# A change to a kernel

A Trainium2 kernel in raw Bass. Each change is traced through the code before it is run; then its result is given, and at the end why.

## The inputs

From the reference program:

~~~python
D_MODEL = 1024
BATCH = 1
SEQ = 256
DEPTH = 1
ATT_HEADS = 8
ATT_KV_HEADS = 2
ATT_HEAD_DIM = 64
ATT_GROUP = ATT_HEADS // ATT_KV_HEADS
WINDOW = 128
BLOCK = 128
ML_HEADS = 4
ML_HEAD_DIM = 128
ML_CHUNK = 64
CONV_WIDTH = 4
MEM_LEN = 256
X_HEADS = 4
X_HEAD_DIM = 128
N_GROUPS = 4
EXPERTS_PER_GROUP = 8
N_EXPERTS = N_GROUPS * EXPERTS_PER_GROUP
TOP_K = 2
D_EXPERT = 512
MOE_BLOCK = 128
EPS = 1e-6
ATT_Q = ATT_HEADS * ATT_HEAD_DIM
ATT_KV = ATT_KV_HEADS * ATT_HEAD_DIM
ML_W = ML_HEADS * ML_HEAD_DIM
MIX_WIDTH = ATT_Q + ML_W
IN_SPLITS = [ATT_Q, ATT_KV, ATT_KV, 2 * ML_W, ML_W, ML_W, 2 * ML_HEADS]
IN_COLS = sum(IN_SPLITS)
IN_OFFSETS = [int(v) for v in np.cumsum(IN_SPLITS)[:-1]]
DEPTH_2 = 2
N_MIXERS = 4
D_FF = 2816
REL_BUCKETS = 32
REL_MAX_DIST = 2048
REL_HEADS = 8
A_HEADS = 8
A_HEAD_DIM = D_MODEL // A_HEADS
IDX_HEADS = 8
IDX_DIM = 64
TOPK_MAX = 256
Q_BLOCK = 128
A_IN = 3 * D_MODEL + IDX_HEADS * IDX_DIM + IDX_DIM + IDX_HEADS
B_CHUNK = 128
B_GROUPS = 8
def setup_inputs(seed=0):
    out = dict(first_inputs(seed))
    for name, value in second_inputs(seed + 1).items():
        if name != "x":
            out[name + "_2"] = value
    return out
def setup_inputs(seed=0):
    import zlib
    import numpy as np
    out = dict(_drawn_inputs(seed))
    spreads = {}
    factors = {'norm_cross': 8.0,
     'norm_mem': 4.162,
     'b_router_group': 16.131,
     'b_router_expert': 4.452,
     'b_b_in_2': 4.06,
     'b_ln_g_2': 3.416,
     'b_ln_b_2': 8.0,
     'norm_ffn': 3.106,
     'b_b_sp_2': 3.334}
    for name, (base, spread) in spreads.items():
        noise = np.random.default_rng([zlib.crc32(name.encode()), seed]).standard_normal(out[name].shape)
        drawn = base * np.exp(spread * noise) if base else spread * noise
        out[name] = __import__('jax').numpy.asarray(drawn.astype(out[name].dtype))
    for name, factor in factors.items():
        out[name] = (out[name] * factor).astype(out[name].dtype)
    return out
~~~

## The kernel

This version passes the check below. Parts that the changes do not touch are left out, as marked.

~~~python
import itertools
import numpy as np
import concourse.bass as bass
from concourse import mybir
from contextlib import ExitStack
F32 = mybir.dt.float32
F32R = mybir.dt.float32r
I32 = mybir.dt.int32
ALU = mybir.AluOpType
ACT = mybir.ActivationFunctionType
AX = mybir.AxisListType
NEG = -1.0e30
# ... lines 13 to 15 left out
SPLIT = 3
PART = 2048
# ... lines 18 to 25 left out
GAIN = {"convb": 0, "convw": 8, "ffn": 40}
T = range(2)
# ... lines 28 to 60 left out
    def up(self, name):
        assert name not in self.now, name
        self.n += self.step
        self.now[name] = self.n
        return self.sem, self.step
    def at(self, name):
        assert not self.known or name in self.known, name
        return self.sem, self.known.get(name, self.step)
# ... lines 69 to 72 left out
def weight_parts():
    parts, stage = [], {}
    def cols(name, at, c0, c1):
        for k in (0, 4):
            parts.append((4, c1 - c0, [(name, at, 128 * k, c0, c1)]))
# ... lines 78 to 83 left out
    def ffn(name, i, j):
# ... lines 85 to 89 left out
    def joined(name, at, spans):
        for k in (0, 4):
            parts.append((4, sum(c1 - c0 for c0, c1 in spans), [(name, at, 128 * k, c0, c1) for c0, c1 in spans]))
# ... lines 93 to 109 left out
    stage["moe"] = len(parts)
    def both(kind, j, blocks):
        stage[kind, j] = (len(parts), len(parts) + 1)
        for r, c in blocks:
            parts.append((4, 1024, [("w_e_" + kind, (0, 2 * j + x), r, c, c + 512) for x in T]))
    rows, columns = ((0, 0), (512, 0)), ((0, 0), (0, 512))
    for j in PAIRS:
        both("gate", j, rows)
        if j:
            both("down", j - 1, columns)
        both("up", j, rows)
    both("down", 15, columns)
    ffn("f0", 0, 0)
# ... lines 123 to 131 left out
    ffn("f1", 0, 1)
    ffn("f2", 1, 0)
# ... lines 134 to 141 left out
    ffn("f3", 1, 1)
    stage["end"] = len(parts)
    return parts, stage
def packed_weights(inputs):
    out = []
    for nk, w, blocks in weight_parts()[0]:
        x = np.concatenate([inputs[name][at][r0:r0 + 128 * nk, c0:c1] for name, at, r0, c0, c1 in blocks], 1)
# ... lines 149 to 151 left out
    buffer, left, after, extra = {}, {}, {}, {}
# ... lines 153 to 159 left out
        after[j] = None
# ... lines 161 to 164 left out
PLACES = {"ua": ((5672, 4096),), "ub": ((38472, 4096),), "uc": ((42568, 4096),), "ud": ((46664, 4096),),
          "ue": ((9768, 4096),), "uf": ((13864, 2048), (50760, 2048)), "ug": ((20008, 4096),), "uh": ((24104, 4096),),
          "ui": ((28200, 4096),), "uj": ((15912, 4096),)}
OPEN = tuple(PLACES)
FILL = (("uf", 0), ("uc", 1), ("ua", 0), ("ua", 1), ("ub", 1), ("ub", 0), ("ue", 0), ("ug", 0), ("uh", 1), ("uc", 0),
        ("ud", 0), ("ud", 1), ("ue", 1), ("uf", 1), ("ug", 1), ("ui", 0), ("uh", 0), ("ui", 1), ("uj", 0), ("uj", 1))
SPLITS, LAST = ("ug", "uh", "ui"), ("ub", "ud", "uj")
STEADY = tuple(n for n in OPEN if n not in SPLITS)
RINGS = {"w0": "ua", "w1": "ua", "w2": "ue", "w3": "ue", "w4": "uf"}
def expert_places(first, n):
    at, oldest = {}, list(OPEN)
    for x in range(n):
        some = OPEN if x < n - 20 else STEADY if x < n - len(LAST) else LAST
        at[first + x] = next(p for p in oldest if p in some)
        oldest.remove(at[first + x])
        oldest.append(at[first + x])
    return at, sorted(RINGS, key=lambda p: (oldest.index(RINGS[p]), p))
# ... lines 182 to 188 stand in the diff
        self.nc, self.a, self.out = nc, a, out
        self.base = -(-nc.sbuf_base // 32) * 32
        self.signals, self.counts = {}, counts
# ... lines 192 to 194 left out
        self.first, self.memory, self.cross, self.moe, self.f0, self.A, self.f1, self.f2, self.B, self.f3, self.end = [
            Stage(make, n) for n in STAGES]
        self.rest = Stage(make, "rest")
        self.w_hi, self.w_lo, self.w_used = make("w_hi"), make("w_lo"), make("w_used")
        self.d = {n: make("d_" + n, 16) for n in LANDINGS}
        self.parts, self.at = weight_parts()
        first, f0 = self.at["moe"], self.at["f0"]
# ... lines 202 to 212 left out
        self.halved = [self.at["up", 15][1], *self.at["down", 15]]
        self.part_at = [0] + list(itertools.accumulate(128 * nk * w for nk, w, _ in self.parts))
        split = [i for i in range(len(self.parts)) if i not in self.expert]
        self.buffer, self.left, self.after, self.extra = split_plan(split, self.at["a_out"])
        for x in range(SPLIT):
            self.left[f0 + x] = max(i for i in self.expert if place[i] in SPLITS)
        at = self.place
# ... lines 220 to 225 left out
        self.ring = at("ring", 5672, RING, PART)
        self.XT = (at("XTh", 15912, 8, 256, dtype=F32R), at("XTl", 17960, 8, 256, dtype=F32R))
        self.wh = at("wh", 20008, SPLIT, PART, dtype=F32R)
        self.wl = at("wl", 26152, SPLIT, PART, dtype=F32R)
        self.PS = ctx.enter_context(nc.psum_tensor("PS", [128, 4096], F32))
        self.xn_d = nc.dram_tensor("xn_d", (256, 1024), F32, kind="Internal").ap()
        self.y_d = nc.dram_tensor("y_d", (512, 1024), F32, kind="Internal").ap()
        self.toep = nc.dram_tensor("toep", (8, 128, 512), F32, kind="Internal").ap()
        self.ident, self.iota, self.ones = [self.const(n) for n in ("ident", "iota", "ones")]
        late = self.cst[:, CONST_AT["eye"][0]:CONST_AT["eye"][0] + LATE_W]
        self.late, self.places, self.before, self.slot = late, late[:, 0:256], late[:, 256:288], late[:, 288:296]
# ... lines 237 to 253 left out
        here = self.here
        self.MT = (here("MTh", 0, 8, 256, dtype=F32R), here("MTl", 2048, 8, 256, dtype=F32R))
# ... lines 256 to 280 left out
        self.W0 = here("W0", 0, PART)
        self.xsm = here("xsm", 0, 2, 1024)
        self.PT = [here(f"PT{x}", 256 * x, 256, dtype=F32R) for x in T]
        self.sg, self.hr_ = here("sg", 512, 512), here("hrows", 1024, 512)
# ... lines 285 to 291 stand in the diff
        self.lists2 = at("ints2", 4976, 64, dtype=I32)
# ... lines 293 to 302 stand in the diff
        self.gseat = here("gseat", 20864, 32)
        self.rseat, self.most = self.gseat[:, 16:32], self.ints[:, 64:65]
        self.upper_r = at("upper_r", 4136, 2, 256, dtype=F32R)
# ... lines 306 to 308 left out
        self.od = at("od", 19496, 2, 4, 32, dtype=F32R)
# ... lines 310 to 313 left out
        self.hT = (here("hTh", 2048, 22, 256, dtype=F32R), here("hTl", 7680, 22, 256, dtype=F32R))
# ... lines 315 to 325 left out
        self.ident_r = here("ident_r", 14976, 128, dtype=F32R)
        self.mk = (here("mk0", 15104, 128, dtype=F32R), here("mk1", 15232, 256, dtype=F32R))
        self.more_a = (here("more_ah", 6144, PART, dtype=F32R), here("more_al", 8192, PART, dtype=F32R))
        self.uT, self.vv = here("uT", 0, 24, 256), here("vv", 6144, 6, 2, 512)
        self.yT = (here("yTh", 6144, 24, 256, dtype=F32R), here("yTl", 0, 24, 256, dtype=F32R))
# ... lines 331 to 336 left out
    def place(self, name, o, *dims, dtype=F32):
        n = int(np.prod(dims))
        assert self.base + 4 * (o + n) <= self.nc.sbuf_usable_end, name
        return self.nc.alloc_sbuf_tensor_at(name, [128, *dims], dtype, offset=self.base + 4 * o).ap()
    def here(self, name, o, *dims, dtype=F32):
        return self.place(name, A0 + o, *dims, dtype=dtype)
# ... lines 343 to 349 left out
    def bank(self, b, n=512, o=0):
        return self.PS[:, b * 512 + o:b * 512 + o + n]
    def gate_bank(self, m, h, c, t):
        return 4 + 2 * t + c % 2 if m is self.f0 else 4 - h + 2 * (c % 2) + t
    def col(self, name, k=0, n=1):
        o = GAIN[name] + k
        return self.gcol[:, o:o + n]
    def raw(self, i):
        n, p = self.parts[i][0] * self.parts[i][1], self.lands[i]
        return self.ring[:, int(p[1]), 0:n]
    def unit_half(self, i, h):
        own = self.units[self.lands[i]]
# ... lines 362 to 367 stand in the diff
    def part_in(self, i):
        return self.a["wt"][self.part_at[i]:self.part_at[i + 1]].rearrange("(p n) -> p n", p=128)
    def pieces(self, i):
        n, b = self.parts[i][0] * self.parts[i][1], self.buffer[i]
        both = (self.wh[:, b, :], self.wl[:, b, :]) if b < SPLIT else self.more_a
        return [x[:, 0:n] for x in both]
# ... lines 374 to 377 left out
def opened(k, place, h):
    m, c, co = k.first, k.cross, k.at["co"]
    return {"ua": ((k.w_lo.at(co - 2),), (k.w_lo.at(co - 1),)), "ub": ((m.s.at("hq1"),), (c.pe.at("xt1.1"), c.s.at("sq1"))),
            "uc": ((c.pe.at("qt1"),), (m.pe.at("ht1"), m.v.at("kc3"))), "ud": ((c.pe.at("sc1.1"),), (c.pe.at("pt1"),)),
            "ue": ((k.w_lo.at(co),), (k.w_lo.at(co + 1),)), "uf": ((k.w_lo.at(co - 3),), (c.pe.at("o1"),)),
            "ug": ((k.w_used.at(co - 1),), (k.w_used.at(co),)), "uh": ((k.w_used.at(co + 1),), (k.w_used.at(co - 1),)),
            "ui": ((k.w_used.at(co),), (k.w_used.at(co + 1),)),
# ... lines 385 to 390 stand in the diff
        for ready in opened(k, place, h):
            sp.wait_ge(*ready)
        load_half(sp, k, i, h, k.landing(i).up((i, int((place, 1 - h) in FILL[0:FILL.index((place, h))]))))
def load_part(sp, k, i):
    if i >= len(k.parts):
        return
# ... lines 397 to 403 stand in the diff
            for h in T:
                load_half(sp, k, i, h, k.landing(i).up((i, h)))
        else:
            sp.dma_start(k.units[k.lands[i]][0], k.part_in(i)).then_inc(*k.landing(i).up((i, 1)))
# ... lines 408 to 410 left out
    if i == k.at["f0"]:
        for x in T:
            sp.dma_start(k.raw(i)[:, HALVES[x]], k.part_in(i)[:, HALVES[x]]).then_inc(
                *(k.landing(i).up(i) if x else k.d["halff"].up(i)))
        return
    sp.dma_start(k.raw(i), k.part_in(i)).then_inc(*k.landing(i).up(i))
def split_hi(s, k, i):
# ... lines 418 to 421 left out
    s.wait_ge(*k.landing(i).at(i))
    s.activation(k.pieces(i)[0], k.raw(i), ACT.Copy).then_inc(*k.w_hi.up(i))
# ... lines 424 to 429 left out
HALVES = (slice(0, 1024), slice(1024, 2048))
def split_half_hi(s, k, i, x):
    s.wait_ge(*(k.landing(i).at(i) if x else k.d[f"half{i}"].at(i)))
    s.activation(k.pieces(i)[0][:, HALVES[x]], k.raw(i)[:, HALVES[x]], ACT.Copy).then_inc(
# ... lines 434 to 443 left out
def rows_of(pe, o, xt, kx, t, w, kw, c0, c1, first, final):
    return three(pe, o, [x[:, kx, 128 * t:128 * t + 128] for x in xt], [x[:, kw, c0:c1] for x in w], first, final)
# ... lines 446 to 448 left out
def add_rows(v, k, m, name, t, nn, b, scale=None):
    xv = k.X[:, t, 512 * nn:512 * nn + 512]
    if scale is None:
        v.tensor_tensor(xv, k.bank(b), xv, ALU.add).then_inc(*m.v.up(name))
    else:
        v.scalar_tensor_tensor(xv, k.bank(b), scale, xv, ALU.mult, ALU.add).then_inc(*m.v.up(name))
def entry_bank(h, t, nn):
    return h + 2 * t + nn if isinstance(h, int) else h[2 * t + nn]
def enter_half(pe, k, m, t, nn, h, xg=None):
# ... lines 458 to 461 left out
        mm = pe.transpose(k.bank(entry_bank(h, t, nn), 128, 128 * j), src[:, t, o:o + 128], k.ident)
    mm.then_inc(*m.pe.up(f"xt{t}.{nn}"))
def enter_tensor(pe, k, m, t, h, xg=None):
    for nn in T:
        enter_half(pe, k, m, t, nn, h, xg)
def enter_gain(v, k, m, t, nn, ready, landed=None, gain=None, xg=None, x=None):
# ... lines 468 to 473 left out
def enter_high(s, k, m, t, h, xt=None, halves=T):
    for nn in halves:
        s.wait_ge(*m.pe.at(f"xt{t}.{nn}"))
        s.activation((k.XT if xt is None else xt)[0][:, 4 * nn:4 * nn + 4, 128 * t:128 * t + 128],
                     k.bank(entry_bank(h, t, nn)).rearrange("p (k i) -> p k i", k=4), ACT.Copy).then_inc(
# ... lines 479 to 482 left out
def plain_half(pe, k, t, nn):
    pe.wait_ge(*k.cross.v.at(f"xx{t}.{nn}"))
    for j in range(4):
        o = 512 * nn + 128 * j
        mm = pe.transpose(k.bank(2 * t + nn, 128, 128 * j), k.X[:, t, o:o + 128], k.ident)
    mm.then_inc(*k.moe.pe.up(f"xt{t}.{nn}"))
def plain_copy(s, k, t, nn):
    s.wait_ge(*k.moe.pe.at(f"xt{t}.{nn}"))
    s.activation(k.xcol[:, 4 * nn:4 * nn + 4, 128 * t:128 * t + 128],
                 k.bank(2 * t + nn).rearrange("p (k i) -> p k i", k=4), ACT.Copy).then_inc(*k.moe.s.up(f"xc{t}.{nn}"))
def moe_squares(s, k, t):
    s.wait_ge(*k.cross.v.at(f"xx{t}.1"))
    s.activation(k.sqm, k.X[:, t, :], ACT.Square, accum_out=k.ss[:, t:t + 1]).then_inc(*k.moe.s.up(f"sq{t}"))
# ... lines 496 to 500 left out
    for nn in halves:
# ... lines 502 to 557 left out
def tail_vector(v, k, m, i, h, nxt, scale=None):
    for t in T:
        for nn in T:
            v.wait_ge(*(k.w_used.at(i) if (t, nn) == (1, 1) else m.pe.at(f"d{t}.{nn}")))
            add_rows(v, k, m, f"x{t}.{nn}", t, nn, h + 2 * t + nn, scale)
# ... lines 563 to 578 left out
def end_rows(v, k, t, c0, c1, name):
    v.wait_ge(*k.end.g.at(f"rs{t}"))
    v.tensor_scalar(k.xg_[:, t, c0:c1], k.xg_[:, t, c0:c1], k.rstd[:, t:t + 1], None, ALU.mult).then_inc(
# ... lines 582 to 592 left out
def rows_part(pe, k, i, xt, p, nparts, jobs):
    pe.wait_ge(*k.w_lo.at(i))
    w = k.weights(i)
    for b, t, c0, c1 in jobs:
        for j in range(4):
            kk = 4 * p + j
            edge = kk == 0, kk == 4 * nparts - 1
            if t is None:
                mm = cols_of(pe, k, b, xt, kk, w, j, c0, c1, *edge)
            else:
                mm = rows_of(pe, k.bank(b, c1 - c0), xt, kk, t, w, j, c0, c1, *edge)
    mm.then_inc(*k.w_used.up(i))
def columns_part(pe, k, m, i, p, xt, banks, name, past, some=range(4)):
    pe.wait_ge(*k.w_lo.at(i))
    w = k.weights(i)
    for c in some:
# ... lines 609 to 615 left out
        elif p:
# ... lines 617 to 626 left out
        pe.matmul(k.bank(b, 128), lhsT=left, rhs=right, start=True, stop=True)
def first_tensor(pe, k):
    m, PS, bank, XT, MT, M = k.first, k.PS, k.bank, k.XT, k.MT, k.memory
# ... lines 630 to 661 left out
        mm = pe.matmul(bank(3, 128, 128 * t), lhsT=k.ones, rhs=k.diag[:, t, :], start=True, stop=True)
# ... lines 663 to 677 left out
        mm = pe.transpose(bank(3, 8, 256 + 8 * t), k.gT[0:8, 128 * t:128 * t + 128], k.ident[0:8, 0:8])
# ... lines 679 to 712 left out
        mm = pe.matmul(bank(7, 128, 128 * t), lhsT=k.ones, rhs=k.diagm[:, t, :], start=True, stop=True)
# ... lines 714 to 733 left out
        mm = pe.matmul(PS[0:4, 3584:3840], lhsT=nlf[:, j, :], rhs=k.upper[:, j, :], start=False, stop=j == 1)
# ... lines 735 to 742 left out
        mm = pe.matmul(PS[:, 2048 + 256 * h:2304 + 256 * h], lhsT=k.sel[:, 128 * h:128 * h + 128], rhs=k.crow,
                       start=True, stop=True)
# ... lines 745 to 757 left out
        mm = pe.matmul(PS[:, 256 * h:256 * h + 256], lhsT=k.cv[:, h, 128:256], rhs=k.cv[:, 4 + h, :], start=True,
                       stop=True)
# ... lines 760 to 790 left out
    def out(p, t, nn, k0):
# ... lines 792 to 798 left out
        elif k0:
# ... lines 800 to 818 left out
    c = k.cross
# ... lines 820 to 822 left out
    def query(p, t):
# ... lines 824 to 832 left out
        elif p:
# ... lines 834 to 883 left out
        for nn in T:
# ... lines 885 to 897 left out
    for nn in T:
        plain_half(pe, k, 0, nn)
    last(1, 1)
def first_vector(v, k):
    m, PS, bank, XT, M, c = k.first, k.PS, k.bank, k.XT, k.memory, k.cross
# ... lines 903 to 906 left out
        for nn in T:
# ... lines 908 to 931 left out
        for nn in T:
# ... lines 933 to 1164 left out
    v.tensor_tensor(k.wrg, k.wr, wide(k.col("ffn", 0, 8), 8, 36), ALU.mult).then_inc(*k.moe.v.up("wrg"))
# ... lines 1166 to 1168 left out
    for t in T:
        for nn in T:
            v.wait_ge(*(k.w_used.at(i + 1) if t and nn else c.pe.at(f"d{t}.{nn}")))
            add_rows(v, k, c, f"xx{t}.{nn}", t, nn, 4 + 2 * t + nn)
        enter_mean(v, k, k.moe, t)
def first_scalar(s, k):
    m, PS, bank, a, XT, M, c = k.first, k.PS, k.bank, k.a, k.XT, k.memory, k.cross
# ... lines 1176 to 1192 left out
    s.activation(k.frow, PS[0:8, 3072:3584], ACT.Copy).then_inc(*m.s.up("frow"))
    split_hi(s, k, k.after[i + 1])
    for t in T:
        s.wait_ge(*m.g.at(f"rs{t}"))
        s.wait_ge(*k.w_used.at(i + 1))
        s.activation(k.vm[:, t, :], bank(4 + t), ACT.Copy, scale=k.rstd[:, t:t + 1]).then_inc(*m.s.up(f"vm{t}"))
# ... lines 1199 to 1207 left out
    s.activation(ga3, ga3, ACT.Exp, scale=-1.0).then_inc(*m.s.up("gexp"))
# ... lines 1209 to 1221 left out
    def turned(t, b, n0):
        s.wait_ge(*m.pe.at(f"pt{t}.{n0}"))
        s.activation(k.pT[:, n0:n0 + 8, :].rearrange("p a b -> p (a b)"), PS[:, 512 * b:512 * b + 1024],
                     ACT.Copy).then_inc(*m.s.up(f"pT{t}.{n0}"))
# ... lines 1226 to 1235 left out
    s.activation(k.crow, PS[0:4, 3584:3840], ACT.Copy).then_inc(*m.s.up("crow"))
# ... lines 1237 to 1243 left out
    for t in T:
        s.activation(k.om[:, t, :], bank(2 + t), ACT.Tanh, scale=k.rh[:, t:t + 1]).then_inc(*m.s.up(f"th{t}"))
# ... lines 1246 to 1248 left out
    for t in T:
# ... lines 1250 to 1254 left out
        s.activation(e4, e4, ACT.Exp, scale=-1.0).then_inc(*m.s.up(f"em{t}"))
    split_hi(s, k, k.after[i + 12])
    for n in range(3):
        s.wait_ge(*m.pe.at(f"st{n}"))
        s.activation(k.pT[:, 4 * n:4 * n + 4, :].rearrange("p a b -> p (a b)"), bank(TURNED[n]), ACT.Copy).then_inc(
            *m.s.up(f"sT{n}"))
    s.wait_ge(*M.g.at("rs1"))
    for t in T:
        s.activation(k.vc[:, t, :], bank(2 + t), ACT.Copy, scale=k.rstdm[:, t:t + 1]).then_inc(*m.s.up(f"vc{t}"))
    split_hi(s, k, k.after[i + 13])
    split_hi(s, k, k.after[i + 14])
    for t in T:
        s.wait_ge(*m.pe.at(f"at{t}"))
        s.activation(XT[0][:, 0:4, 128 * t:128 * t + 128], bank(2 + t).rearrange("p (k i) -> p k i", k=4),
                     ACT.Copy).then_inc(*m.s.up(f"ah{t}"))
# ... lines 1270 to 1278 left out
    for t in T:
        s.wait_ge(*m.pe.at(f"ht{t}"))
        s.activation(XT[0][:, 4:8, 128 * t:128 * t + 128], bank(2 + t).rearrange("p (k i) -> p k i", k=4),
                     ACT.Copy).then_inc(*m.s.up(f"hh{t}"))
# ... lines 1283 to 1289 left out
    def row(t):
        s.wait_ge(*(k.w_used.at(i + 1) if t else c.pe.at("q0")))
        s.activation(k.qrow[:, t, :], bank(t), ACT.Copy).then_inc(*c.s.up(f"q{t}"))
# ... lines 1293 to 1295 left out
    s.activation(k.upper_r, k.upper, ACT.Copy).then_inc(*k.moe.s.up("upper"))
    row(1)
    for t in T:
        for h in range(4):
# ... lines 1300 to 1302 left out
            s.activation(k.Lc[:, t, h, :], PS[:, o:o + 256], ACT.Exp, bias=k.mx[:, 4 * t + h:4 * t + h + 1],
                         scale=k.r128[:, t:t + 1], accum_out=k.dn[:, 8 + 4 * t + h:9 + 4 * t + h]).then_inc(
                *c.s.up(f"ex{t}.{h}"))
    def high(t):
        s.wait_ge(*c.pe.at(f"o{t}"))
        s.activation(XT[0][:, 0:4, 128 * t:128 * t + 128], bank(t).rearrange("p (h s) -> p h s", h=4),
                     ACT.Copy).then_inc(*c.s.up(f"oh{t}"))
    high(0)
    s.wait_ge(*c.pe.at("pt1"))
    s.activation(k.pcT[:, 1].rearrange("p a b -> p (a b)"), PS[:, 3072:4096], ACT.Copy).then_inc(*c.s.up("pT1"))
    high(1)
    moe_squares(s, k, 0)
    for nn in T:
        plain_copy(s, k, 0, nn)
def first_gpsimd(g, k):
    m, a, M, c = k.first, k.a, k.memory, k.cross
    g.dma_start(k.rtab[0:32, :], a["rel_table_2"]).then_inc(*k.d["rel"].up("rtab"))
    g.dma_start(k.hot, a["hot"][0:32]).then_inc(*k.d["rel"].up("hot"))
    g.wait_ge(*k.landing(1).at(1))
# ... lines 1322 to 1353 left out
def first_sync(sp, k):
# ... lines 1355 to 1357 left out
    for i in T:
        for x in T:
            sp.dma_start(k.raw(i)[:, HALVES[x]], k.part_in(i)[:, HALVES[x]]).then_inc(
                *(k.landing(i).up(i) if x else k.d[f"half{i}"].up(i)))
# ... lines 1362 to 1370 left out
    for i in range(5, k.at["moe"]):
        load_part(sp, k, i)
def moe_tensor(pe, k):
    m, bank = k.moe, k.bank
# ... lines 1375 to 1390 left out
    pe.wait_ge(*k.cross.v.at("xx1.1"))
    for t, nn in ((1, 0), (1, 1), (0, 1), (0, 0)):
# ... lines 1393 to 1398 left out
    pe.wait_ge(*m.v.at("both"))
    for t, j in ((0, 0), (1, 0), (1, 1)):
        mm = pe.matmul(bank(0, 32, 32 * t), lhsT=k.upper_r[:, j, 128 * t:128 * t + 128], rhs=k.both[:, j, :],
                       start=False, stop=(t, j) == (1, 1))
    mm.then_inc(*m.pe.up("ranks"))
    for j in range(2):
        mm = pe.matmul(bank(1, 32), lhsT=k.upper_r[:, 0, 128:256], rhs=k.both[:, j, :], start=j == 0, stop=j == 1)
# ... lines 1406 to 1408 left out
def tokens_in(pe, k, j):
    m, H = k.moe, k.H0 if j == 0 else k.H
# ... lines 1411 to 1419 left out
def seats_tensor(pe, k):
    m = k.moe
    pe.wait_ge(*m.v.at("Rk"))
    pe.wait_ge(*m.v.at("odp"))
    for q in range(4):
        mm = pe.matmul(k.bank(2, 16), lhsT=k.Rk[:, q, :], rhs=k.odp[:, q, :], start=q == 0, stop=q == 3)
    mm.then_inc(*m.pe.up("slots"))
    pe.wait_ge(*m.v.at("odr1"))
    pe.wait_ge(*m.v.at("odg"))
    for q in range(4):
        mm = pe.matmul(k.bank(3, 32), lhsT=k.Rk[:, q, :].bitcast(F32), rhs=k.odg[:, q, :], start=q == 0, stop=q == 3)
    mm.then_inc(*m.pe.up("gates"))
def slots_tensor(pe, k, m, od, p=""):
    pe.wait_ge(*m.v.at(p + "Rk"))
    out = k.bank(2, 2 * od.shape[3]).rearrange("p (n x) -> p n x", n=2)
    for q in range(4):
        mm = pe.matmul(out, lhsT=k.rest_Rk[:, q, :], rhs=od[:, q], start=q == 0, stop=q == 3)
    mm.then_inc(*m.pe.up(p + "slots"))
def experts_tensor(pe, k):
    m, bank = k.moe, k.bank
# ... lines 1440 to 1444 left out
    def some(i, h, b, left, first, final):
        for n in (2 * h, 2 * h + 1):
            for x in T:
                o = slice(64 * x, 64 * x + 64)
# ... lines 1449 to 1451 left out
    def product(i, b, left, first, final):
        if i in k.halved:
            pe.wait_ge(*k.d[f"end{k.halved.index(i)}"].at(i))
            some(i, 0, b, left, first, final)
            pe.wait_ge(*k.landing(i).at((i, 1)))
        else:
            pe.wait_ge(*k.landing(i).at((i, 1)))
# ... lines 1459 to 1465 stand in the diff
        for x, ready in ((0, m.s.at(f"yh{j}.{nn}")), (1, m.v.at(f"yl{j}.{nn}"))):
# ... lines 1467 to 1477 stand in the diff
            pe.wait_ge(*m.s.at(f"si{j - 1}"))
        wide_part("gate", j, 0, 0)
        if j:
# ... lines 1481 to 1483 left out
            seats_tensor(pe, k)
        wide_part("gate", j, 1, 0)
        if j:
# ... lines 1487 to 1499 stand in the diff
            tokens_in(pe, k, j + 1)
        wide_part("up", j, 1, 1)
    f, i = k.f0, k.at["f0"]
    def rows(t, k0, k1):
        for kk in range(k0, k1):
            mm = rows_of(pe, bank(k.gate_bank(f, 0, 0, t)), k.XT, kk, t, k.weights(i + kk // 4), kk % 4, 0, 512, kk == 0,
# ... lines 1506 to 1513 stand in the diff
    pe.wait_ge(*m.v.at("PT15"))
    down(15, 0)
    d = k.at["down", 15][1]
    pe.wait_ge(*k.d["end2"].at(d))
    some(d, 0, 3, k.hT_, True, True)
    combine(15, 0)
    pe.wait_ge(*k.landing(d).at((d, 1)))
# ... lines 1521 to 1524 left out
    combine(15, 1)
# ... lines 1526 to 1542 left out
def moe_vector(v, k):
    m, bank = k.moe, k.bank
    st, wk = k.st, k.wk
    v.wait_ge(*k.d["late"].at("late"))
    for t in T:
        v.wait_ge(*m.g.at(f"rs{t}"))
        v.wait_ge(*m.pe.at(("lg0", "lg")[t]))
        v.scalar_tensor_tensor(k.rt[:, t, :], bank(5 - t, 36), k.rstd[:, t:t + 1], k.brout, ALU.mult,
                               ALU.add).then_inc(*m.v.up(f"rt{t}"))
    g1, e1, g2, idx = st[:, 0:2], st[:, 2:4], st[:, 4:6], st[:, 6:8]
    gl = k.rt[:, :, 0:4]
    oh, ex = wk[:, 0, :, 0:4], k.gx
    el, o1, o2 = wk[:, 1, :, :], wk[:, 2, :, :], wk[:, 3, :, :]
    def first_hit(p, ready, vals, n, hit, best, mark=ALU.is_equal):
        io, before = [x[:, 0:n].unsqueeze(1).broadcast_to([128, 2, n]) for x in (k.iota, k.before)]
# ... lines 1558 to 1570 left out
    r4 = k.rt[:, :, 4:36].rearrange("p t (g x) -> p t g x", g=4)
# ... lines 1572 to 1575 left out
    first_hit("top", "eb", el, 32, o1, g1)
    v.wait_ge(*m.v.at("top"))
    v.scalar_tensor_tensor(el, o1, NEG, el, ALU.mult, ALU.add).then_inc(*m.v.up("el2"))
    first_hit("sec", "el2", el, 32, o2, e1)
    v.wait_ge(*m.v.at("sec"))
    v.tensor_tensor(k.both, o1, o2, ALU.add).then_inc(*m.v.up("both"))
# ... lines 1582 to 1591 left out
    for t in T:
        v.tensor_scalar(k.H0[:, t, :], k.ranks, k.rk0[:, t:t + 1], None, ALU.is_equal).then_inc(*m.v.up(f"Ha0.{t}"))
    for t in T:
        v.wait_ge(*m.v.at(f"Ha0.{t}"))
        v.scalar_tensor_tensor(k.H0[:, t, :], k.ranks, k.rk0[:, 2 + t:3 + t], k.H0[:, t, :], ALU.is_equal,
                               ALU.add).then_inc(*m.v.up(f"H0.{t}"))
# ... lines 1598 to 1600 left out
    v.tensor_tensor(k.odp, k.o12p, wide(k.slot[:, 4:8], 4, 16), ALU.mult).then_inc(*m.v.up("odp"))
# ... lines 1602 to 1612 left out
    v.tensor_tensor(k.odg[:, :, 0:16], k.o12p, wide(k.st[:, 0:4], 4, 16), ALU.mult).then_inc(*m.v.up("odg"))
    for q in T:
        v.tensor_tensor(k.odg[:, 2 * q:2 * q + 2, 16:32], k.o12p[:, 2 * q:2 * q + 2], wide(k.rstd, 2, 16),
# ... lines 1616 to 1623 left out
    n = lists.shape[1]
    v.tensor_scalar(k.none[:, 0:n], k.bank(2, n), 0.0, float(NONE), ALU.is_equal, ALU.mult).then_inc(*m.v.up(p + "none"))
    v.wait_ge(*m.v.at(p + "none"))
    v.scalar_tensor_tensor(lists, k.bank(2, n), -1.0, k.none[:, 0:n], ALU.add, ALU.add).then_inc(*m.v.up(p + "lists"))
# ... lines 1628 to 1638 stand in the diff
    if j > 1:
        v.wait_ge(*m.pe.at(f"xt{j - 1}.1g"))
    for t in T:
        v.tensor_scalar(k.H[:, t, :], k.Rk[:, t, :].bitcast(F32), k.o12p[:, t, j:j + 1], None, ALU.mult).then_inc(
            *m.v.up(f"Ha{j}.{t}"))
    for t in T:
        v.wait_ge(*m.v.at(f"Ha{j}.{t}"))
        v.scalar_tensor_tensor(k.H[:, t, :], k.Rk[:, 2 + t, :].bitcast(F32), k.o12p[:, 2 + t, j:j + 1], k.H[:, t, :],
                               ALU.mult, ALU.add).then_inc(*m.v.up(f"H{j}.{t}"))
def experts_vector(v, k):
# ... lines 1649 to 1660 stand in the diff
    v.wait_ge(*m.pe.at("gates"))
    v.tensor_copy(k.gseat, k.bank(3, 32)).then_inc(*m.v.up("gseat"))
    v.wait_ge(*m.v.at("lists"))
    v.wait_ge(*m.v.at("gseat"))
    for j in PAIRS:
        places(j)
# ... lines 1667 to 1676 stand in the diff
            v.wait_ge(*m.pe.at(f"ht{j - 1}"))
        v.scalar_tensor_tensor(k.hr_, bank(1), k.rseat[:, j:j + 1], k.sg, ALU.mult, ALU.mult).then_inc(*m.v.up(f"pr{j}"))
        if j == 15:
            v.wait_ge(*k.d["gf"].at("gf"))
# ... lines 1681 to 1683 left out
    def entered(t, nn):
        o = slice(512 * nn, 512 * nn + 512)
# ... lines 1686 to 1707 left out
def gates_vector(v, k):
    m = k.moe
# ... lines 1710 to 1722 left out
def moe_scalar(s, k):
    m, PS = k.moe, k.PS
# ... lines 1725 to 1733 left out
    seats_first(s, k, 0)
def experts_scalar(s, k):
    m, bank = k.moe, k.bank
# ... lines 1737 to 1745 stand in the diff
        if j:
            s.wait_ge(*k.w_used.at(k.at["down", j - 1][1]))
        s.activation(k.hT_.rearrange("p k i -> p (k i)"), bank(1), ACT.Copy).then_inc(*m.s.up(f"hc{j}"))
    for j in PAIRS:
# ... lines 1750 to 1754 left out
        s.activation(k.sg, bank(0), ACT.Silu, scale=k.rseat[:, j:j + 1]).then_inc(*m.s.up(f"si{j}"))
# ... lines 1756 to 1761 left out
    def residual(t, nn):
        s.wait_ge(*f.v.at(f"xg{t}.{nn}"))
        s.activation(k.X[:, t, 512 * nn:512 * nn + 512], bank(4 + 2 * t + nn), ACT.Copy).then_inc(*m.s.up(f"x{t}.{nn}"))
    def split_high(x):
        s.wait_ge(*(k.landing(a) if x else k.d["halff"]).at(a))
        s.activation(k.pieces(a)[0][:, HALVES[x]], k.raw(a)[:, HALVES[x]], ACT.Copy).then_inc(
# ... lines 1768 to 1785 left out
def moe_gpsimd(g, k):
    m = k.moe
    enter_gpsimd(g, k, m)
def experts_gpsimd(g, k):
    m = k.moe
# ... lines 1791 to 1796 left out
def rest_tensor(pe, k):
    m, bank = k.rest, k.bank
    xT = k.yr[:, 1, :]
    pe.wait_ge(*k.moe.s.at("xc0.0g"))
    pe.wait_ge(*k.moe.v.at("xc0.1g"))
    for b, e, n in ROUNDS:
# ... lines 1803 to 1806 left out
        pe.wait_ge(*k.d["rest_xg"].at(n))
        if n:
            pe.wait_ge(*k.d["rest_yd"].at(n - 1))
# ... lines 1810 to 1813 left out
        for q in T:
            for x in T:
                pe.wait_ge(*k.d["rest_w"].at((n, q, x)))
# ... lines 1817 to 1826 left out
        for x in T:
            pe.wait_ge(*k.d["rest_w"].at((n, 2, x)))
# ... lines 1829 to 1832 left out
    pe.wait_ge(*k.d["rest_yd"].at(63))
    for t in T:
        pe.wait_ge(*m.v.at(f"xy{t}.1"))
        for nn in T:
            mm = pe.matmul(bank(4 + 2 * t + nn), lhsT=k.ident, rhs=k.yy[t][:, 512 * nn:512 * nn + 512], start=False,
# ... lines 1838 to 1847 stand in the diff
        if n == 0:
            for x in T:
                v.tensor_tensor(k.od[:, x], k.wk[:, 2:4].rearrange("p q t x -> p (q t) x"),
# ... lines 1851 to 1854 left out
        elif e == 0:
            v.tensor_scalar(k.rk, k.rk, -128.0, None, ALU.add).then_inc(*m.v.up("rk1"))
        if e == 0:
            slots_ranks(v, k, m, m.v.at(f"rk{b}"), k.places[:, 1:129], k.rest_Rk, f"b{b}.")
# ... lines 1859 to 1868 left out
        v.wait_ge(*k.d["rest_yd"].at(n))
    v.wait_ge(*k.d["rest_yy"].at(3))
# ... lines 1871 to 1876 left out
def rest_scalar(s, k):
    m = k.rest
    for t in T:
        s.wait_ge(*m.v.at(f"xg{t}"))
        s.activation(k.xsm[:, t, :], k.xsm[:, t, :], ACT.Copy, scale=k.rstd[:, t:t + 1]).then_inc(*m.s.up(f"xn{t}"))
# ... lines 1882 to 1884 left out
    s.wait_ge(*k.d["rest_yd"].at(63))
    s.wait_ge(*m.pe.at("added"))
def rest_gpsimd(g, k):
# ... lines 1888 to 1895 left out
    for b, e, n in ROUNDS:
        if e == 0:
            g.wait_ge(*m.v.at(f"b{b}.lists"))
        if n:
            g.wait_ge(*k.d["rest_yd"].at(n - 1))
        g.indirect_dma_start(out=k.rest_x, out_offset=None, in_=k.xn_d,
                             in_offset=bass.IndirectOffsetOnAxis(ap=k.gix2[:, e:e + 1], axis=0), bounds_check=255,
                             oob_is_err=False).then_inc(*k.d["rest_xg"].up(n))
        g.wait_ge(*m.v.at(f"y{n}"))
        g.indirect_dma_start(out=k.y_d, out_offset=bass.IndirectOffsetOnAxis(ap=k.six2[:, e:e + 1], axis=0),
                             in_=k.yr[:, 0, :], in_offset=None, bounds_check=511,
                             oob_is_err=False).then_inc(*k.d["rest_yd"].up(n))
    g.wait_ge(*k.d["rest_yd"].at(63))
    for q in range(4):
        g.dma_start(k.yy[q], k.y_d[128 * q:128 * q + 128, :]).then_inc(*k.d["rest_yy"].up(q))
    g.wait_ge(*k.d["rest_yy"].at(3))
    g.wait_ge(*m.v.at("xy1.1"))
def rest_sync(sp, k):
    m = k.rest
    sp.wait_ge(*k.d["xn"].at("xn"))
    sp.wait_ge(*k.moe.pe.at("xt0.1g"))
    for b, e, n in ROUNDS:
        for q, name in enumerate(("gate", "up", "down")):
            for x, i in enumerate(k.at[name, e // 2]):
                if x:
                    sp.wait_ge(*m.pe.at(f"w{n}.{q}.0"))
                elif q:
                    sp.wait_ge(*m.pe.at(f"w{n}.{q - 1}.1"))
                elif n:
                    sp.wait_ge(*m.pe.at(f"w{n - 1}.2.1"))
                of = k.part_in(i).rearrange("p (k x n) -> p k x n", k=4, x=2)[:, :, e % 2, :]
# ... lines 1927 to 1932 stand in the diff
    m = k.f0
    for t in T:
        s.wait_ge(*k.moe.s.at(f"x{t}.1"))
# ... lines 1936 to 1966 left out
def ffn_tensor(pe, k, m, i, h, nxt):
# ... lines 1968 to 1976 left out
    for c in range(1, 11):
# ... lines 1978 to 1980 left out
        elif m is k.f0:
            pe.wait_ge(*k.moe.s.at("x0.1"))
            pe.wait_ge(*k.moe.s.at("x1.1"))
# ... lines 1984 to 2021 left out
def ffn_scalar(s, k, m, i, h, nxt, factor):
    def turn(c, b):
        for t in T:
            s.wait_ge(*m.pe.at(f"ht{c}.{t}"))
            s.activation(k.hT[0][:, 2 * c:2 * c + 2, 128 * t:128 * t + 128],
                         k.bank(b[t], 256).rearrange("p (k i) -> p k i", k=2), ACT.Copy).then_inc(
                *m.s.up(f"th{c}.{t}"))
    for c in range(11):
# ... lines 2030 to 2036 left out
        for t in T:
            if c >= 2:
                s.wait_ge(*m.v.at(f"pr{c - 2}.{t}"))
            s.activation(k.hs[:, 2 * (c % 2) + t, :], k.bank(k.gate_bank(m, h, c, t), 256), ACT.Silu,
                         scale=k.rstd[:, t:t + 1]).then_inc(*m.s.up(f"si{c}.{t}"))
# ... lines 2042 to 2052 left out
        for nn in range(2):
# ... lines 2054 to 2059 left out
A_HEADS = ((slice(0, 8),), (slice(0, 4), slice(4, 8)))
def a_columns(pe, k, i, p, name, past, width=128):
# ... lines 2062 to 2064 left out
    for c in range(4):
# ... lines 2066 to 2072 left out
        elif p:
            mm.then_inc(*m.pe.up(f"{name}.{c}"))
def a_tensor(pe, k, nxt):
    m, PS, XT, bank = k.A, k.PS, k.XT, k.bank
# ... lines 2077 to 2081 left out
        mm = pe.matmul(bank(3, 128, 128 * t), lhsT=k.ones, rhs=k.diag[:, t, :], start=True, stop=True)
# ... lines 2083 to 2086 left out
        mm = cols_of(pe, k, 2, XT, kk, k.weights(i + 4), kk, 0, 72, kk == 0, kk == 7)
    mm.then_inc(*k.w_used.up(i + 4))
    def index(b, t, n0, n1):
        for n in range(n0, n1):
            h = head_at(n)
            lo = 64 * (h % 2)
            mm = pe.matmul(PS[:, 512 * b + A_W[t] * (n - n0):512 * b + A_W[t] * (n - n0 + 1)],
                           lhsT=k.qi[lo:lo + 64, h // 2, 128 * t:128 * t + 128],
                           rhs=(k.ki2 if lo else k.ki)[lo:lo + 64, 0:A_W[t]], start=True, stop=True)
        mm.then_inc(*m.pe.up(f"ix{t}.{n0}"))
# ... lines 2097 to 2101 left out
        mm = pe.transpose(bank(3, 8, 8 * t), k.ki[64:72, 128 * t:128 * t + 128], k.ident[64:72, 64:72])
# ... lines 2103 to 2105 left out
    index(0, 0, 0, 8)
    a_columns(pe, k, i, 1, "q0", "qi")
    pe.wait_ge(*m.s.at("re0.0"))
    index(0, 1, 0, 4)
    a_columns(pe, k, i + 2, 0, "q1", "q0")
    pe.wait_ge(*m.v.at("wi"))
    index(2, 1, 4, 8)
# ... lines 2113 to 2164 left out
    def out(p, t):
        nn = p // 2
# ... lines 2167 to 2174 left out
        elif p % 2:
# ... lines 2176 to 2179 left out
    values(1, 2, 0, 8).then_inc(*m.pe.up("o1"))
# ... lines 2181 to 2187 left out
def a_vector(v, k, nxt):
    m, PS, XT, bank = k.A, k.PS, k.XT, k.bank
# ... lines 2190 to 2215 left out
    def index(t, n):
        h = 8 * t + head_at(n)
        if n == 0:
            v.wait_ge(*m.s.at(f"re{t}.0"))
            v.wait_ge(*m.v.at("wi"))
            v.tensor_scalar(k.sc[t], rel[t][:, 0, :], k.wi[:, h:h + 1], None, ALU.mult).then_inc(*m.v.up(f"ix{t}.0"))
            return
        if n == 4 and t:
            v.wait_ge(*m.s.at("re1.4"))
        v.wait_ge(*m.v.at(f"ix{t}.{n - 1}"))
        v.scalar_tensor_tensor(k.sc[t], rel[t][:, n, :], k.wi[:, h:h + 1], k.sc[t], ALU.mult, ALU.add).then_inc(
            *m.v.up(f"ix{t}.{n}"))
# ... lines 2228 to 2246 left out
    for n in range(8):
        index(0, n)
# ... lines 2249 to 2257 left out
    for c in range(4):
        leave("q1", c, k.qA[:, 4 + c, :], i + 3)
        index(1, c)
    split_lo(v, k, k.after[i + 3])
    for n in range(4, 8):
        index(1, n)
# ... lines 2264 to 2319 left out
    for nn in T:
# ... lines 2321 to 2335 left out
def a_scalar(s, k, nxt):
# ... lines 2337 to 2347 left out
    def turned(t, b, n0):
        s.wait_ge(*m.pe.at(f"pt{t}.{n0}"))
        s.activation(k.pa[t][:, 128 * n0:128 * n0 + 1024], PS[:, 512 * b:512 * b + 1024], ACT.Copy).then_inc(
            *m.s.up(f"pa{t}.{n0}"))
    def high(t):
        s.wait_ge(*m.pe.at(f"o{t}"))
        s.activation(XT[0][:, :, 128 * t:128 * t + 128],
                     PS[:, 1024 * t:1024 * t + 1024].rearrange("p (h s) -> p h s", h=8), ACT.Copy).then_inc(
# ... lines 2356 to 2359 left out
    s.activation(k.ident_r, k.ident, ACT.Copy).then_inc(*m.s.up("ident"))
# ... lines 2361 to 2399 left out
def b_tensor(pe, k, nxt):
    m, bank, XT = k.B, k.bank, k.XT
# ... lines 2402 to 2412 left out
        mm = pe.matmul(bank(3, 128, 128 * t), lhsT=k.ones, rhs=k.diagb[:, t, :], start=True, stop=True)
# ... lines 2414 to 2453 left out
    for p in range(9):
        if p % 2 == 0:
            pe.wait_ge(*m.v.at(f"yl{p // 2}"))
# ... lines 2457 to 2459 left out
def b_vector(v, k, nxt):
    m, bank = k.B, k.bank
# ... lines 2462 to 2521 left out
    def product(n):
        u = k.uT[:, 4 * n:4 * n + 4, :]
        v.wait_ge(*m.s.at(f"u{n}.3"))
        v.wait_ge(*m.v.at(f"g{n}.3"))
        v.tensor_tensor(u, u, k.gated[n % 2], ALU.mult).then_inc(*m.v.up(f"y{n}"))
    def low(n):
        h, l = [x[:, 4 * n:4 * n + 4, :] for x in k.yT]
        v.wait_ge(*m.s.at(f"yh{n}"))
        v.tensor_tensor(l, k.uT[:, 4 * n:4 * n + 4, :], h.bitcast(F32), ALU.subtract).then_inc(*m.v.up(f"yl{n}"))
    i += 12
    for n in range(6):
# ... lines 2533 to 2548 left out
        if n == 1:
            gate(0)
            gate(1)
            product(0)
        if n == 2:
            shift(2)
            gate(2)
            product(1)
            low(0)
        if n == 3:
            shift(3)
            gate(3)
            product(2)
            low(1)
        if n == 4:
            shift(4)
            product(3)
# ... lines 2566 to 2569 left out
            product(4)
            low(3)
    product(5)
# ... lines 2573 to 2577 left out
def b_scalar(s, k, nxt):
    m = k.B
    i = k.at["b_in"]
    for n in range(6):
# ... lines 2582 to 2586 left out
        if n == 1:
            s.wait_ge(*m.pe.at("wsum"))
            s.activation(k.wsum.rearrange("p a b -> p (a b)"), k.PS[:, 0:1024], ACT.Copy).then_inc(*m.s.up("wsum"))
# ... lines 2590 to 2596 left out
    def high(n):
        s.wait_ge(*m.v.at(f"y{n}"))
        s.activation(k.yT[0][:, 4 * n:4 * n + 4, :], k.uT[:, 4 * n:4 * n + 4, :], ACT.Copy).then_inc(*m.s.up(f"yh{n}"))
# ... lines 2600 to 2676 left out
def scalar_program(s, k):
# ... lines 2678 to 2693 left out
    for nn, total in enumerate((k.ss, k.ss2)):
        o = slice(512 * nn, 512 * nn + 512)
# ... lines 2696 to 2700 left out
    s.activation(k.xg_[:, 1, 512:1024], k.xg_[:, 1, 512:1024], ACT.Copy, scale=k.rstd[:, 1:2]).then_inc(
# ... lines 2702 to 2704 left out
def gpsimd_program(g, k):
# ... lines 2706 to 2718 left out
    load_gain(g, k, k.B, a["norm_g_2"][1, 1], k.f2.v.at("xg1.1"))
    b_gpsimd(g, k)
    enter_gpsimd(g, k, k.f3)
    load_gain(g, k, k.end, a["final_g_2"], k.f3.v.at("xg1.1"))
# ... lines 2723 to 2733 stand in the diff
        c1 = (1024, 512)[t]
        sp.wait_ge(*k.end.v.at(f"out{t}"))
        sp.dma_start(k.out[0, 128 * t:128 * t + 128, 0:c1], k.xg_[:, t, 0:c1]).then_inc(*k.d["out"].up(t))
# ... lines 2737 to 2762 left out
def kernel(**inputs):
# ... lines 2764 to 2767 left out
    arrays.update(in_cst=cst, in_hot=hot, in_zero=np.zeros((1, 1024), np.float32), in_wt=packed_weights(inputs))
    counts = {}
    for _ in range(2):
        nc = _bacc.Bacc("TRN2", target_bir_lowering=False, num_devices=1)
        a = {n[3:]: nc.dram_tensor(n, v.shape, mybir.dt.from_np(v.dtype), kind="ExternalInput").ap()
             for n, v in arrays.items()}
        out = nc.dram_tensor("out_0", (1, 256, 1024), F32, kind="ExternalOutput").ap()
# ... lines 2775 to 2777 left out
~~~

## The check

Each version is built for the chip and then run in the instruction-level simulator with its race detector on. The run must end, and the outputs must be finite and agree with the reference within bounds. A version can fail by a data race, a semaphore race, a deadlock, NaN or inf, wrong values, a read of memory that it has not written, or a refusal by the build. The simulator fills memory that was never written with NaN and refuses most reads of bytes that still belong to an earlier tile.

## Change 1, to the kernel above

~~~diff
--- before.py
+++ after.py
@@ -182,7 +182,7 @@
 STAGES = ("first", "memory", "cross", "moe", "f0", "A", "f1", "f2", "B", "f3", "end")
 LANDINGS = ("ident", "cst", "rows", "x0", "x1", "rel", "ones", "mem", "b", "toep", "sel", "gmix", "gmem", "ga", "gl", "gc", "late", "gf", "gn", "gcn", "wr", "xn", "zero", "bt", "ki",
             "wsp", "bsp", "bcol", "bv", "gain", "out", "out2", "w0", "half0", "half1", "end0", "end1", "end2", "halff", "ua", "ub", "uc", "ud", "ue", "uf", "ug", "uh", "ui", "uj", "w1", "w2", "w3", "w4",
-            "rest_xg", "rest_w", "rest_yd", "rest_yy")
+            "rest_xg", "rest_u", "rest_w", "rest_yd", "rest_yy")
 A0 = 32296
 class Kernel:
     def __init__(self, nc, ctx, a, out, counts):
@@ -285,7 +285,7 @@
         self.hT_ = here("hTs", 1536, 4, 128)
         self.sqm = here("sqm", 2048, 1024)
         self.gffn = here("gffn", 3072, 1024)
-        self.y = (here("yh", 2048, 1024, dtype=F32R), here("yl", 3072, 1024, dtype=F32R))
+        self.y = (here("yh", 2048, 512, dtype=F32R), here("yl", 2560, 512, dtype=F32R))
         self.gfin = here("gfin", 13344, 1024)
         self.Z, self.none = at("Z", 4648, 4, 32), at("none", 4912, 64)
         self.rt, self.both = here("rt", 6080, 2, 36), at("both", 4848, 2, 32, dtype=F32R)
@@ -293,10 +293,11 @@
         self.six2, self.gix2 = self.lists2[:, 0:32], self.lists2[:, 32:64]
         self.wr, self.wrg_flat = here("wr", 20512, 8, 36), at("wrg", 4648, 384)
         self.wrg = self.wrg_flat[:, 0:288].rearrange("p (k n) -> p k n", n=36)
-        self.xgT = (here("xgT0", 4096, 8, 128), here("xgT1", 5120, 8, 128))
+        self.xgT = here("xgT", 3072, 8, 128)
+        self.kept = here("kept", 4096, PART)
         self.Rk, self.H = at("Rk", 4136, 4, 128, dtype=F32R), at("H", 4648, 2, 128)
-        self.rest_Rk, self.H0 = here("rest_Rk", 5120, 4, 128, dtype=F32R), here("H0", 5632, 2, 128)
-        self.odp, self.odg = here("odp", 5888, 4, 16, dtype=F32R), here("odg", 5952, 4, 32)
+        self.rest_Rk, self.H0 = here("rest_Rk", 5120, 4, 128, dtype=F32R), here("H0", 1536, 2, 128)
+        self.odp, self.odg = here("odp", 1024, 4, 16, dtype=F32R), here("odg", 1088, 4, 32)
         self.o12p = here("o12p", 20512, 4, 16)
         self.wk = here("wk", 20512, 4, 2, 32)
         self.ints, self.tok = here("ints", 20776, 72, dtype=I32), here("tok", 20848, 16)
@@ -362,6 +363,8 @@
         return own[h] if len(own) == 2 else own[0][:, PART * h:PART * h + PART]
     def expert_rows(self, i, n, x):
         o = 1024 * (n % 2) + 512 * x
+        if i == self.at["down", 15][1] and n < 2:
+            return self.kept[:, o:o + 512]
         return self.unit_half(i, n // 2)[:, o:o + 512]
     def landing(self, i):
         return self.d[self.lands[i]]
@@ -385,6 +388,9 @@
             "uj": ((k.moe.pe.at("lg"),), (k.w_used.at(co + 1),))}[place][h]
 def load_half(sp, k, i, h, signal):
     sp.dma_start(k.unit_half(i, h), k.part_in(i)[:, PART * h:PART * h + PART]).then_inc(*signal)
+def load_kept(sp, k, signal):
+    i = k.at["down", 15][1]
+    sp.dma_start(k.kept, k.part_in(i)[:, 0:PART]).then_inc(*signal)
 def fill_places(sp, k, some):
     for place, h in some:
         i = k.at["moe"] + OPEN.index(place)
@@ -397,7 +403,9 @@
     j = k.before_it[i]
     if i in k.expert:
         sp.wait_ge(*k.w_used.at(j))
-        if i in k.halved:
+        if i == k.at["down", 15][1]:
+            load_half(sp, k, i, 1, k.landing(i).up((i, 1)))
+        elif i in k.halved:
             load_half(sp, k, i, 0, k.d[f"end{k.halved.index(i)}"].up(i))
             load_half(sp, k, i, 1, k.landing(i).up((i, 1)))
         elif len(k.units[k.lands[i]]) == 2:
@@ -1459,7 +1467,7 @@
             some(i, 0, b, left, first, final)
         some(i, 1, b, left, first, final).then_inc(*k.w_used.up(i))
     def wide_part(kind, j, p, b):
-        product(k.at[kind, j][p], b, k.xgT[j % 2][:, 4 * p:4 * p + 4], p == 0, p == 1)
+        product(k.at[kind, j][p], b, k.xgT[:, 4 * p:4 * p + 4], p == 0, p == 1)
     def down(j, nn):
         product(k.at["down", j][nn], 2 + nn, k.hT_, True, True)
     def combine(j, nn):
@@ -1467,11 +1475,11 @@
             pe.wait_ge(*ready)
             for t in T:
                 mm = pe.matmul(bank(4 + 2 * t + nn), lhsT=k.PT[j % 2][:, 128 * t:128 * t + 128],
-                               rhs=k.y[x][:, 512 * nn:512 * nn + 512], start=False, stop=(j, x) == (15, 1))
+                               rhs=k.y[x], start=False, stop=(j, x) == (15, 1))
                 if (j, x) == (15, 1):
                     mm.then_inc(*m.pe.up(f"c{t}.{nn}"))
-        if j < 15 and nn:
-            mm.then_inc(*m.pe.up(f"c{j}"))
+        if j < 15:
+            mm.then_inc(*m.pe.up(f"cd{j}.{nn}"))
     for j in PAIRS:
         pe.wait_ge(*m.s.at(f"xc{j}.0g"))
         if j:
@@ -1487,13 +1495,13 @@
             pe.wait_ge(*m.s.at(f"hc{j - 1}"))
             for nn in T:
                 down(j - 1, nn)
+            pe.wait_ge(*m.v.at(f"PT{j - 1}"))
+            combine(j - 1, 0)
         wide_part("up", j, 0, 1)
         if j == 15:
             continue
         if j:
-            pe.wait_ge(*m.v.at(f"PT{j - 1}"))
-            for nn in T:
-                combine(j - 1, nn)
+            combine(j - 1, 1)
         if j < 15:
             if j == 0:
                 pe.wait_ge(*m.v.at("gseat"))
@@ -1506,8 +1514,6 @@
                          kk == 7)
         return mm
     wide_part("up", 15, 1, 1)
-    pe.wait_ge(*m.v.at("PT14"))
-    combine(14, 0)
     turn_h(15)
     combine(14, 1)
     pe.wait_ge(*m.s.at("hc15"))
@@ -1628,11 +1634,13 @@
 def seats_first(s, k, j):
     s.wait_ge(*k.moe.pe.at(f"xt{j}.0g"))
     for x in range(4):
-        one = s.activation(k.xgT[j % 2][:, x, :], k.bank(2, 128, 128 * x), ACT.Copy, scale=k.col("ffn", x))
+        one = s.activation(k.xgT[:, x, :], k.bank(2, 128, 128 * x), ACT.Copy, scale=k.col("ffn", x))
     one.then_inc(*k.moe.s.up(f"xc{j}.0g"))
 def seats_second(v, k, j):
     v.wait_ge(*k.moe.pe.at(f"xt{j}.1g"))
-    v.tensor_tensor(k.xgT[j % 2][:, 4:8, :], k.bank(3).rearrange("p (k i) -> p k i", k=4),
+    if j:
+        v.wait_ge(*k.w_used.at(k.at["up", j - 1][1]))
+    v.tensor_tensor(k.xgT[:, 4:8, :], k.bank(3).rearrange("p (k i) -> p k i", k=4),
                     wide(k.col("ffn", 4, 4), 4, 128), ALU.mult).then_inc(*k.moe.v.up(f"xc{j}.1g"))
 def tokens_out(v, k, j):
     m = k.moe
@@ -1649,12 +1657,11 @@
     m, bank = k.moe, k.bank
     def places(j):
         if j >= 2:
-            v.wait_ge(*m.pe.at(f"c{j - 2}"))
+            v.wait_ge(*m.pe.at(f"cd{j - 2}.1"))
         v.tensor_scalar(k.PT[j % 2], k.places, k.tok[:, j:j + 1], None, ALU.is_equal).then_inc(*m.v.up(f"PT{j}"))
     def low(j, nn):
-        o = slice(512 * nn, 512 * nn + 512)
         v.wait_ge(*m.s.at(f"yh{j}.{nn}"))
-        v.scalar_tensor_tensor(k.y[1][:, o], bank(2 + nn), k.gseat[:, j:j + 1], k.y[0][:, o].bitcast(F32), ALU.mult,
+        v.scalar_tensor_tensor(k.y[1], bank(2 + nn), k.gseat[:, j:j + 1], k.y[0].bitcast(F32), ALU.mult,
                                ALU.subtract).then_inc(*m.v.up(f"yl{j}.{nn}"))
     tokens_out(v, k, 1)
     slots_lists(v, k, m, k.tok)
@@ -1667,10 +1674,10 @@
         if j:
             low(j - 1, 0)
             low(j - 1, 1)
+        if j < 14:
+            tokens_out(v, k, j + 2)
         if j < 15:
             seats_second(v, k, j + 1)
-        if j < 14:
-            tokens_out(v, k, j + 2)
         v.wait_ge(*m.s.at(f"si{j}"))
         v.wait_ge(*k.w_used.at(k.at["up", j][1]))
         if j:
@@ -1737,9 +1744,11 @@
     s.wait_ge(*m.v.at("gseat"))
     def high(j, nn):
         s.wait_ge(*k.w_used.at(k.at["down", j][nn]))
-        if j:
-            s.wait_ge(*m.pe.at(f"c{j - 1}"))
-        s.activation(k.y[0][:, 512 * nn:512 * nn + 512], bank(2 + nn), ACT.Copy,
+        if j and not nn:
+            s.wait_ge(*m.pe.at(f"cd{j - 1}.1"))
+        elif nn:
+            s.wait_ge(*m.pe.at(f"cd{j}.0" if j < 15 else "c1.0"))
+        s.activation(k.y[0], bank(2 + nn), ACT.Copy,
                      scale=k.gseat[:, j:j + 1]).then_inc(*m.s.up(f"yh{j}.{nn}"))
     def turned(j):
         s.wait_ge(*m.pe.at(f"ht{j}"))
@@ -1838,10 +1847,13 @@
                            stop=False)
     mm.then_inc(*m.pe.up("added"))
     pe.wait_ge(*m.pe.at("added"))
+    pe.wait_ge(*k.d["rest_u"].at("kept"))
 def rest_vector(v, k):
     m, bank = k.rest, k.bank
     xT, odd = k.yr[:, 1, :], k.df[:, 0:4]
     v.wait_ge(*k.d["gn"].at("gn"))
+    v.wait_ge(*k.d["end2"].at(k.at["down", 15][1]))
+    v.wait_ge(*k.d["uj"].at((k.at["moe"] + OPEN.index("uj"), 1)))
     for t in T:
         v.tensor_tensor(k.xsm[:, t, :], k.X[:, t, :], k.gffn, ALU.mult).then_inc(*m.v.up(f"xg{t}"))
     for b, e, n in ROUNDS:
@@ -1927,6 +1939,8 @@
                 sp.dma_start(k.W0.rearrange("p (k n) -> p k n", k=4), of).then_inc(*k.d["rest_w"].up((n, q, x)))
     sp.wait_ge(*k.d["rest_yd"].at(63))
     sp.wait_ge(*m.v.at("xy1.1"))
+    load_half(sp, k, k.at["moe"] + OPEN.index("uj"), 1, k.d["rest_u"].up("uj"))
+    load_kept(sp, k, k.d["rest_u"].up("kept"))
 def moe_settled(eng, k):
     eng.wait_ge(*k.moe.v.at("most"))
 def moe_end_scalar(s, k):
@@ -2723,11 +2737,12 @@
     enter_gpsimd(g, k, k.end)
 def sync_program(sp, k):
     first_sync(sp, k)
-    fill_places(sp, k, FILL[:-1])
+    fill_places(sp, k, FILL)
+    sp.wait_ge(*k.cross.pe.at("o1"))
+    load_kept(sp, k, k.d["end2"].up(k.at["down", 15][1]))
     moe_settled(sp, k)
     with sp.If(sp.value_load(k.most[0:1, :]) > SEATS):
         rest_sync(sp, k)
-    fill_places(sp, k, FILL[-1:])
     for i in range(k.at["moe"] + len(OPEN), len(k.parts)):
         load_part(sp, k, i)
     for t in T:
~~~

### Trace

1. Hunks in order.
   - LANDINGS gains `rest_u`.
   - `y` halves: yh at 2048..2560, yl at 2560..3072 (`here` words).
   - `xgT` becomes one buffer at 3072..4096. New `kept` starts at 4096 with PART words. H0 moves to 1536, odp to 1024, odg to 1088.
   - `expert_rows` reads `kept` for the last down part, n < 2. `load_kept` is new. `load_part` loads only half 1 of that part.
   - PE: `xgT` unindexed, `rhs=k.y[x]`, signals `cd{j}.{nn}`, combine(j-1,0) moved before up part 0, combine(14,0) moved into trip 15.
   - Seats: `seats_second` waits for `up` of j-1. `tokens_out` goes ahead of it.
   - `high` waits on cd names, and on `c1.0` for j = 15.
   - Rest branch: waits on end2 and uj, then reloads uj half 1 and kept.
   - SP: whole FILL, wait `o1`, `load_kept`, then the If.

2. Single y half. Does high(j,1) overwrite y[0] while it is still read? Its readers are low(j,0) on the Vector queue and combine(j,0) on PE. PE waits `yh{j}.0` and `yl{j}.0` before its matmuls, and `cd{j}.0` comes on the last of them. high(j,1) waits `cd{j}.0`, so both readers are behind it. low(j,1) waits `yh{j}.1`, hence also follows cd{j}.0, which protects y[1]. high(j+1,0) waits `cd{j}.1`. For j = 15, nn = 1 the name is `c1.0`, which combine(15,0) raises on its t = 1, x = 1 matmul. The names match.

3. PE order and deadlock.
   - Trip j = 1: gate parts, wait hc0, down(0,0) into bank 2, down(0,1) into bank 3, wait PT0, combine(0,0), up part 0, combine(0,1), tokens_in(2), up part 1.
   - combine(0,1) needs high(0,1), which needs cd0.0, already issued. low(0,0) and low(0,1) stand at the front of the vector trip.
   - Trip 15: down(14,*), combine(14,0), up part 0, `continue`. Afterwards come up part 1, turn_h(15), combine(14,1), then the wait for hc15. high(15,0) needs cd14.1, which is raised before down(15,0).
   - No cycle appears in the printed lines. The scalar lines 1750 to 1754 are left out.

4. Single xgT. seats_first(j+1) writes planes 0 to 3 after `xt{j+1}.0g`. tokens_in(j+1) stands after up part 0 of j on PE, and the Trainium skill's tensor-engine page states that matmuls complete in program order, so the readers of those planes are done. seats_second(j+1) writes planes 4 to 7 after w_used of `k.at["up", j][1]`, the last reader. That part is issued after tokens_in(j+1) and needs nothing from seats_second(j+1). `tokens_out(v, k, j + 2)` waits `xt{j+1}.1g`, which depends on H{j+1} from an earlier trip. This holds.

5. Banks 2 and 3. tokens_in(j+1) overwrites them after combine(j-1,1) has waited for yl{j-1}.1, so the last low has read bank 3. high and low of half 0 came earlier. Ordered.

6. Address sums in the `here` area. PT 0..512, sg 512..1024, hrows 1024..1536, hT_ 1536..2048, yh and yl to 3072, xgT to 4096. `kept` takes PART = 2048 words: 4096..6144. What else lies there?
   - rest_Rk 5120..5632, used by the rest branch, which reloads kept at its end.
   - `self.rt, self.both = here("rt", 6080, 2, 36)`: 72 words, 6080..6152.
   So kept and rt share words 6080..6144, 64 words per partition. `both` uses `at`, so it is elsewhere. The old xgT1 also ended at 6144, but it was first written at seat 1, after routing. The moved odg used to end exactly at 6080.

7. Is the kept DMA ordered with rt?
   - SP waits in `fill_places`, the last being (uj, 1) with `(k.w_used.at(co + 1),)`, then `sp.wait_ge(*k.cross.pe.at("o1"))`, then starts the DMA with end2. `moe_settled` stands after the DMA, so `most` holds nothing back.
   - The vector engine writes rt after `m.g.at(f"rs{t}")` and `m.pe.at(("lg0", "lg")[t])`, and then reads `k.rt[:, :, 0:4]` and `k.rt[:, :, 4:36]`.
   - The printed waiters on end2 are PE before down part 15, and `rest_vector`. Both come after routing. No added line puts an end2 wait before the rt writes, and none makes SP wait for rt's last reader.
   - The DMA writes 128 × 2048 words, 1 MiB, taking several microseconds from about the end of cross. The rt writes follow cross by the residual add, the mean and the router matmuls. Neither order is enforced.
   This is an unordered write against write and read in SBUF. A late DMA would also put weight bytes into the router logits.

8. Could end2's wait reach the vector engine by another path? end2 is a DMA landing. Issue of later DMAs on SP gives no completion, and the Trainium skill's DMA page says only the full increment on its semaphore does. `most` flows from vector to SP, not back. Not closed.

9. Remaining places.
   - odp 1024..1088 is written in moe_vector and read by `seats_tensor` in experts trip 0. If the rest branch runs, W0 at 0..2048 overwrites it in between. odp was at 5888 before. `odp` would then hold W0's bytes, but only if the count exceeds SEATS, which the page does not settle.
   - gffn 3072..4096 now lies over xgT, whose first fill is before `rest_vector` reads gffn. The gffn load is left out, so this is left open.
   - H0 at 1536 is read by tokens_in(0), before hT_ is first written by turned(0).
   - odp and odg against hrows: pr0 follows the vector's own wait for `gates`, after seats_tensor's reads.

10. Weighing. The y and xgT reuse is ordered throughout. The overlap of kept (4096..6144) with rt (6080..6152) is met on every schedule, whatever the branch does, since `load_kept` runs unconditionally before the If. The race detector should name the DMA write against the vector's rt accesses. Any value error from it, or from the rest branch, would come later. The forecast is a data race.

Verdict before the run: it fails with a data race (chance of passing: 6 in 100).

### Result

The version failed with a data race.

~~~text
RaceCondition: Single-core race (core 0)
WRITE(kept_124) without proper synchronization with prior op READ(rt_118) which is DVE instruction #230, but this WRITE is only synchronized with DVE instructions through #225. The current op is SDMA packets on HWDGE queue of SP (qSPDynamicHW) engines 0,1,2,3,4,5,6,7,8,9,10,11,12,13,14,15 (#53 on engine 0).
Prior Instruction I-12353 : DVE TensorTensor wait:S[s_moe_vector]>=6 out=[dt.float32@wk_132_set:[[256, 128], [32, 2], [1, 4]]] in=[dt.float32@rt_118_set:[[72, 128], [36, 2], [1, 4]], dt.float32@small_54_set+192:[[512, 128], [1, 2], [0, 4]]] op=AluOpType.is_equal  update:S[s_moe_vector]++1
Current Instruction I-17397 :  SP DMACopy wait:S[s_cross_tensor]>=17 out=[dt.float32@kept_124_set:[[2048, 128], [1, 2048]]] in=[dt.float32@in_wt_set+55844864:[[4096, 128], [1, 2048]]] queue=qSPDynamicHW mode=Copy oob_is_err=True cce_op=AluOpType.bypass single_packet=False ant_dge_precooked=True  update:S[s_d_end2]+=16
~~~

## Trying a fix

Step 7 found it: the current DMA writes `kept` (4096..6144) over `rt` (6080..6152), while its wait covers DVE only through #225 and `rt` is read at #230. Starting `load_kept` after `moe_settled` supplies the missing order without another address.

~~~diff
--- before.py
+++ after.py
@@ -2740,6 +2740,6 @@
     fill_places(sp, k, FILL)
     sp.wait_ge(*k.cross.pe.at("o1"))
+    moe_settled(sp, k)
     load_kept(sp, k, k.d["end2"].up(k.at["down", 15][1]))
-    moe_settled(sp, k)
     with sp.If(sp.value_load(k.most[0:1, :]) > SEATS):
         rest_sync(sp, k)
~~~

`most` likely follows every read of `rt` on the in-order vector queue, so its wait should cover #230. The load stays ahead of the branch, and nothing printed before `most` waits for `end2`, so no deadlock is added. A left-out late reader of `rt`, another tenant of 4096..6144, or the rest branch writing `W0` over `odp` could still fail. These are the main doubts. Chance of passing: 70 in 100.

The patched version passed the check.

The pass confirms that the wait for `most` orders the `kept` write behind the reads of `rt`. That `most` follows them was a guess at left-out lines, and the run bears it out; the patched version was not run on a chip. The patch cures the fault. It gives up the overlap of this load with routing up to `most`, but the load still precedes the branch. Moving `rt` off the shared words is another place to mend.

## Why change 1 failed

The rule, from the message and the code, is that a DMA write over a buffer already in use by another engine's compute needs a wait that follows, directly or through other engines, the last earlier access to its bytes. The wait for `("uj", 0)` in FILL, `k.moe.pe.at("lg")`, puts the load behind the router matmuls, but routing reads `rt` after those. That the bound in the message comes through `lg` is likely; the message does not name that link.

Before the change nothing but `rt` among the printed buffers used the 64 shared words that early: `xgT1`, 5120 to 6144, was first filled for seat 1, after routing.

A chip could be harmed too: a DMA landing before the read turns part of the logits into weights (not run).

The trace in hindsight. The forecast was right. Steps 6 to 8 decided it: the 64-word overlap and the missing wait are exact. Step 7 is false in its timing: "from about the end of cross". FILL includes `("uj", 0)`, whose wait is `k.moe.pe.at("lg")`, so the DMA starts only after the router matmuls. Step 3 left the scalar lines open, and step 9 the `gffn` load. Step 9's doubt about `odp` at 1024 under `W0`, if the rest branch runs, also stands in the patched version, as does `gffn` over `xgT`. The pass shows nothing of a branch that is not taken, so neither is settled.

To carry over. When a load into a fixed address is hoisted ahead of a phase, add up its full range against every buffer placed there, and find a wait on the issuing queue that follows, directly or through other engines, the last access to each one used before the load. A buffer used only afterwards needs its first write ordered behind the last reader of the loaded data, or, as in the rest branch, behind the load's completion, with the data reloaded after the buffer's last use.
